# A change to a kernel

A Trainium2 kernel in raw Bass. Each change is traced through the code before it is run; then its result is given, and at the end why.

## The inputs

From the reference program:

~~~python
D_MODEL = 1024
BATCH = 1
SEQ = 256
DEPTH = 2
N_META = 16
DN_HEADS = 4
DN_DK = 128
DN_DV = 128
DN_KEY = DN_HEADS * DN_DK
DN_VAL = DN_HEADS * DN_DV
CONV_W = 4
CHUNK = 64
SA_HEADS = 8
SA_DH = 64
SA_W = SA_HEADS * SA_DH
IDX_HEADS = 8
IDX_DH = 64
K_MAX = 256
Q_BLOCK = 128
ROPE_THETA = 10000.0
MIX_W = DN_VAL + SA_W
N_GROUPS = 4
EXP_PER_GROUP = 8
N_EXPERTS = N_GROUPS * EXP_PER_GROUP
TOP_K_IN_GROUP = 2
D_EXPERT = 256
DEEPNORM_ALPHA = (2.0 * DEPTH) ** 0.25
DEEPNORM_BETA = (8.0 * DEPTH) ** -0.25
SPLIT_SIZES = (DN_KEY, DN_KEY, DN_VAL, DN_VAL, DN_HEADS, DN_HEADS,
               SA_W, SA_W, SA_W, IDX_HEADS * IDX_DH, IDX_DH, IDX_HEADS)
SPLIT_POINTS = tuple(int(s) for s in np.cumsum(SPLIT_SIZES)[:-1])
D_IN_PROJ = int(sum(SPLIT_SIZES))
VALUE_COLS = (2, 8)
F32 = jnp.float32
MEM_LEN = 256
NSA_HEADS = 8
NSA_GROUPS = 2
NSA_HEAD_DIM = 64
CMP_BLOCK = 32
CMP_STRIDE = 16
CMP_HIDDEN = 4 * NSA_HEAD_DIM
SEL_BLOCK = 64
N_SEL = 16
WINDOW = 512
GLA_HEADS = 4
def setup_inputs(seed=0):
    out = dict(first_inputs(seed))
    for name, value in second_inputs(seed + 1).items():
        if name != "x":
            out[name + "_2"] = value
    return out
def setup_inputs(seed=0):
    import zlib
    import numpy as np
    out = dict(_drawn_inputs(seed))
    spreads = {}
    factors = {'dn_norm_g': 5.228,
     'b_grp': 5.007,
     'b_rtr': 4.242,
     'ln_mix_2': 5.64,
     'b_merge_2': 8.0,
     'nsa_q_norm_2': 8.0,
     'nsa_k_norm_2': 8.0,
     'cmp_pe_2': 29.596,
     'gla_b_gate_2': 8.0,
     'gla_norm_2': 8.0,
     'mem_norm_2': 8.0,
     'mem_q_norm_2': 8.0,
     'mem_k_norm_2': 8.0,
     'ln_mlp_2': 3.414}
    for name, (base, spread) in spreads.items():
        noise = np.random.default_rng([zlib.crc32(name.encode()), seed]).standard_normal(out[name].shape)
        drawn = base * np.exp(spread * noise) if base else spread * noise
        out[name] = jnp.asarray(drawn.astype(out[name].dtype))
    for name, factor in factors.items():
        out[name] = (out[name] * factor).astype(out[name].dtype)
    return out
~~~

## The kernel

This version passes the check below. Parts that the changes do not touch are left out, as marked.

~~~python
from contextlib import ExitStack
import numpy as np
import concourse.bass as bass
from concourse import mybir
F32 = mybir.dt.float32
I32 = mybir.dt.int32
ALU = mybir.AluOpType
ACT = mybir.ActivationFunctionType
AX = mybir.AxisListType
P = 128
D = 1024
KT = D // P
# ... lines 13 to 15 left out
T = SEQ + N_META
# ... lines 17 to 20 left out
BLOCKS_GROUP = P // SLOTS_BLOCK
MAX_BLOCKS = EXPERTS + 2 * T // SLOTS_BLOCK
MAX_GROUPS = -(-MAX_BLOCKS // BLOCKS_GROUP)
ALPHA = (2.0 * DEPTH) ** 0.25
# ... lines 25 to 30 stand in the diff
        self.in_slot = [0] * SLOTS
        self.last_in_slot = [None] * SLOTS
        self.chunks = {}
        self.n = 0
    def add(self, name, slot, dmas=1):
        before = self.last_in_slot[slot]
        self.in_slot[slot] += 16 * dmas
        self.chunks[name] = (slot, self.in_slot[slot], None if before is None else before + 1)
        self.last_in_slot[slot] = self.n
        self.n += 1
# ... lines 41 to 44 left out
        before = self.chunks[name][2]
        return None if before is None else (self.used, before)
def constants():
    i = np.arange(P)
    c = {}
    c["ident"] = np.eye(P)
    c["ones"] = np.ones((P, P))
    c["mean_w"] = np.full((P, P), 1.0 / D)
    c["cum"] = i[:, None] <= i[None, :]
    c["incl"] = i[:, None] >= i[None, :]
    lv = [((i[:, None] >> l) == (i[None, :] >> l) + 1) & ((i[:, None] >> l) % 2 == 1) for l in range(7)]
    c["level0"] = lv[0]
# ... lines 57 to 72 stand in the diff
    c["rank4"] = np.broadcast_to(4.0 - np.arange(4), (P, 4))
    c["rank8"] = np.broadcast_to(8.0 - np.arange(8), (P, 8))
    return {k: np.ascontiguousarray(v, np.float32) for k, v in c.items()}
class Buffers:
    pass
def load_constants(nc, ctx, arrays, tag=""):
    buffers = {}
    done = ctx.enter_context(nc.semaphore("constants_loaded" + tag))
    for name, a in arrays.items():
        src = nc.inline_tensor(a, name="c_" + name + tag).ap()
        dst = ctx.enter_context(nc.sbuf_tensor("k_" + name + tag, list(a.shape), F32))
        full = tuple(slice(None) for _ in a.shape)
        nc.sync.dma_start(dst[full], src[full]).then_inc(done, 16)
# ... lines 86 to 88 left out
AHEAD = 3
def load_ahead(nc, m, A, l):
    w_in = A["w_in"].rearrange("l (k p) n -> l p k n", p=P)
    for c in range(AHEAD):
        w = m.W[:, c, :].rearrange("p (k n) -> p k n", k=KT)
        nc.sync.dma_start(w, w_in[l, :, :, 512 * c:512 * c + 512]).then_inc(m.ahead, 16)
def projections(nc, m, l, A, S):
    w_in = A["w_in"].rearrange("l (k p) n -> l p k n", p=P)
    W, ring, ps = m.W, m.ring, m.ps
    plan = [("conv", f"in{c}", 128 * j, 4 * c + j) for c in range(3) for j in range(4)]
# ... lines 99 to 111 stand in the diff
    with nc.Block() as block:
        @block.sync
        def _(sp):
            pr = m.prm
            src = [(0, 48, A["conv_w"].rearrange("l j (t f) -> l (j t) f", f=P)[l]),
# ... lines 117 to 121 left out
            for r0, n, ap in src:
                sp.dma_start(pr[r0:r0 + n, :], ap).then_inc(S["params_loaded"], 16)
            bc = m.rows
            sp.dma_start(bc[:, 0:4], A["a_log"].rearrange("l (a n) -> l a n", a=1)[l].to_broadcast([P, 4])).then_inc(S["rows_loaded"], 16)
            sp.dma_start(bc[:, 4:8], A["dt_bias"].rearrange("l (a n) -> l a n", a=1)[l].to_broadcast([P, 4])).then_inc(S["rows_loaded"], 16)
            sp.dma_start(bc[:, 8:12], A["b_grp"].rearrange("l (a n) -> l a n", a=1)[l].to_broadcast([P, 4])).then_inc(S["rows_loaded"], 16)
            sp.dma_start(bc[:, 12:44], A["b_rtr"].rearrange("l (a n) -> l a n", a=1)[l].to_broadcast([P, 32])).then_inc(S["rows_loaded"], 16)
# ... lines 129 to 136 stand in the diff
                slot = ring.chunks[name][0]
                done = ring.loaded[slot]
                w = W[:, slot, :].rearrange("p (k n) -> p k n", k=KT)
                if c < 8:
                    c0 = 512 * c + (8 if c >= 4 else 0)
                    sp.dma_start(w[:, :, :], w_in[l, :, :, c0:c0 + 512]).then_inc(done, 16)
                else:
                    sp.dma_start(w[:, :, 0:8], w_in[l, :, :, 2048:2056]).then_inc(done, 16)
# ... lines 145 to 162 stand in the diff
                if chunk == "in0":
                    pe.wait_ge(m.ahead, l * (16 * AHEAD) + 16 * AHEAD)
                elif chunk != last_chunk and int(chunk[2:]) >= AHEAD:
                    pe.wait_ge(*ring.arrived(chunk))
                if chunk != last_chunk:
                    last_chunk = chunk
# ... lines 169 to 171 left out
                for k in range(KT):
                    st = dict(start=(k == 0), stop=(k == KT - 1))
                    if kind == "sv":
                        t0, nt = TILES[idx]
                        mm = nc.tensor.matmul(bank[0:nt, 0:512], m.hT[:, k, t0:t0 + nt], w[:, k, :], **st)
                    elif kind == "bai":
                        t0, nt = TILES[idx]
                        mm = nc.tensor.matmul(bank[0:nt, 0:16], m.hT[:, k, t0:t0 + nt], w[:, k, 0:16], **st)
                    else:
                        mm = nc.tensor.matmul(bank[:, 0:T], w[:, k, c0:c0 + P], m.hT[:, k, :], **st)
# ... lines 182 to 202 stand in the diff
                        if idx >= 3:
                            act.wait_ge(S["conv"], idx - 2)
                        nc.scalar.activation(m.xpad[:, idx % 3, 3:3 + T], src[:, 0:T], ACT.Copy).then_inc(S["proj_by_act"], 1)
# ... lines 206 to 221 stand in the diff
            nc.vector.tensor_copy(m.prmT[:, 0:81], ps[7][:, 0:81])
            dve.drain()
            for n, (kind, chunk, c0, idx) in enumerate(plan):
                if kind == "conv":
                    dve.wait_ge(S["proj_by_act"], idx + 1)
                    if idx >= 2:
                        dve.wait_ge(S["conv_silu"], idx - 1)
                    y = m.conv_out[:, idx % 2, :]
                    for j in range(4):
                        x = m.xpad[:, idx % 3, j:j + T]
                        wj = m.prmT[:, 12 * j + idx:12 * j + idx + 1]
                        if j == 0:
                            i = nc.vector.tensor_scalar(y, x, wj, None, ALU.mult)
                        else:
                            i = nc.vector.scalar_tensor_tensor(y, x, wj, y, ALU.mult, ALU.add)
# ... lines 237 to 251 stand in the diff
                    nc.vector.tensor_copy(m.bai[0:nt, idx, :], ps[n % 4][0:nt, 0:16]).then_inc(S["proj_by_dve"], 1)
def delta_rule(nc, m, S, ctx):
    ps = m.ps
    H = 4
    q4, k4, v4 = m.qkvT[:, 0:4, :], m.qkvT[:, 4:8, :], m.qkvT[:, 8:12, :]
    def sb(name, shape):
        return ctx.enter_context(nc.sbuf_tensor(name, shape, F32))
# ... lines 259 to 286 left out
    def over_cols(ap, n, w):
        return ap.unsqueeze(2).to_broadcast([n, H, w])
    def over_heads(ap, n, w):
        return ap.unsqueeze(1).to_broadcast([n, H, w])
# ... lines 291 to 293 left out
    for _, nt in TILES:
        base.append(base[-1] + 5 + levels(nt))
    lev_base = [0]
    for _, nt in TILES:
        lev_base.append(lev_base[-1] + levels(nt) - 1)
    def on_tensor(pe):
# ... lines 300 to 305 left out
        for c, (t0, n) in enumerate(TILES):
# ... lines 307 to 312 left out
            for h in range(H):
                nc.tensor.transpose(ps[0][0:n, h * P:(h + 1) * P], k4[:, h, t0:t0 + n], m.ident[:, :])
            for h in range(H):
                mm = nc.tensor.transpose(ps[1][0:n, h * P:(h + 1) * P], v4[:, h, t0:t0 + n], m.ident[:, :])
# ... lines 317 to 325 left out
            for h in range(H):
                nc.tensor.transpose(ps[4][0:n, h * P:h * P + n], Lm[0:n, h, 0:n], m.ident[0:n, 0:n])
            for h in range(H):
                mm = nc.tensor.transpose(ps[0][0:n, h * P:h * P + n], Am[0:n, h, 0:n], m.ident[0:n, 0:n])
# ... lines 330 to 375 left out
    def on_scalar(act):
# ... lines 377 to 380 left out
        nc.scalar.activation(gt[:, 0, :, :], m.bai[:, :, 0:4], ACT.Exp, scale=-1.0)
# ... lines 382 to 390 left out
        for c, (t0, n) in enumerate(TILES):
# ... lines 392 to 400 left out
            nc.scalar.activation(AT[0:n, :, 0:n], b4(ps[0], n, n), ACT.Copy)
            for v in range(1, levels(n)):
                yield base[c] + 2.2 + v
                act.wait_ge(S["d_LX"], lev_base[c] + v)
                nc.scalar.activation(Pm[0:n, :, 0:n], b4(ps[2], n, n), ACT.Copy)
# ... lines 406 to 408 left out
            nc.scalar.activation(wT[:, :, 0:n], b4(ps[0], P, n), ACT.Copy)
            nc.scalar.activation(u[0:n, :, :], b4(ps[1], n), ACT.Copy)
# ... lines 411 to 413 left out
            nc.scalar.activation(oT[:, :, t0:t0 + n], b4(ps[3], P, n), ACT.Copy)
# ... lines 415 to 423 left out
    def on_vector(dve):
        yield 0
        dve.wait_ge(S["rows_loaded"], 16 * 6)
        a = m.bai[:, :, 4:8]
        nc.vector.tensor_tensor(gt[:, 2, :, :], a, m.rows[:, 4:8].unsqueeze(1).to_broadcast([P, 3, H]), ALU.add)
        nc.vector.memset(St[:, :, :], 0.0)
        nc.vector.tensor_scalar(m.bai[:, :, 0:4], m.bai[:, :, 0:4], -80.0, None, ALU.max)
# ... lines 431 to 440 left out
        nc.vector.scalar_tensor_tensor(gate[:, :, :], gt[:, 2, :, :], -1.0,
                                       gt[:, 1, 0:1, :].to_broadcast([P, 3, H]), ALU.mult, ALU.mult)
# ... lines 443 to 447 left out
        for c, (t0, n) in enumerate(TILES):
# ... lines 449 to 457 left out
            nc.vector.tensor_tensor(egc[0:n, 3, :].unsqueeze(2), GB[0:n, :, n - 1:n], gc[0:n, :].unsqueeze(2), ALU.subtract)
# ... lines 459 to 477 left out
            idn = over_heads(m.ident[0:n, 0:n], n, n)
# ... lines 479 to 512 left out
            nc.vector.tensor_tensor(St[:, :, :], St[:, :, :], eGB[:, :, n - 1:n].to_broadcast([P, H, P]), ALU.mult)
# ... lines 514 to 524 left out
def sparse_attention(nc, m, S, ctx):
    ps = m.ps
    NH = 8
    def sb(name, shape):
        return ctx.enter_context(nc.sbuf_tensor(name, shape, F32))
# ... lines 530 to 544 left out
    def on_tensor(pe):
        for c, (t0, n) in enumerate(TILES):
            ns = t0 + n
            for h in range(NH):
# ... lines 549 to 554 left out
                nc.tensor.matmul(ps[6 + h % 2][0:n, 0:ns], m.iqT[half(h), h // 2, t0:t0 + n], m.ikT[half(h), 0:ns],
                                 start=True, stop=True).then_inc(S["s_idx"], 1)
            for h in range(NH):
# ... lines 558 to 562 left out
                nc.tensor.matmul(ps[6 + h % 2][0:n, 0:ns], m.sqT[half(h), h // 2, t0:t0 + n], m.skT[half(h), h // 2, 0:ns],
# ... lines 564 to 566 left out
            for h in range(NH):
# ... lines 568 to 571 left out
                for j in range(c + 1):
                    s0, w = TILES[j]
                    mm = nc.tensor.transpose(ps[6 + h % 2][0:w, j * P:j * P + n], lg[0:n, h, s0:s0 + w], m.ident[0:n, 0:n])
# ... lines 575 to 579 left out
                for j in range(c + 1):
                    s0, w = TILES[j]
                    mm = nc.tensor.matmul(ps[5][half(h), 0:n], m.sv[0:w, j, h * 64:(h + 1) * 64],
                                          pT[0:w, h % 2, j, 0:n], start=(j == 0), stop=(j == c))
                mm.then_inc(S["s_pv"], 1)
    def on_scalar(act):
        for c, (t0, n) in enumerate(TILES):
# ... lines 587 to 607 left out
            for h in range(NH):
# ... lines 609 to 617 left out
                if h % 2:
                    yield order(c, 27.9 + h)
                    act.wait_ge(S["s_pv"], q + 1)
                    nc.scalar.activation(m.mixT[:, 4 + h // 2, t0:t0 + n], ps[5][:, 0:n], ACT.Copy).then_inc(S["s_out"], 1)
# ... lines 622 to 673 left out
    while any(o is not None for o in order):
# ... lines 675 to 730 left out
def mix_and_route(nc, m, S):
    W, ring, ps = m.W, m.ring, m.ps
    with ExitStack() as ctx:
        def sb(name, shape):
            return ctx.enter_context(nc.sbuf_tensor(name, shape, F32))
# ... lines 736 to 748 left out
        with nc.Block() as block:
            @block.tensor
            def _(pe):
# ... lines 752 to 765 left out
                for c, (t0, n) in enumerate(TILES):
# ... lines 767 to 769 left out
                for c, (t0, n) in enumerate(TILES):
                    for y in range(2):
# ... lines 772 to 774 left out
                        for k in range(4):
                            mm = nc.tensor.transpose(ps[q % 2][0:n, k * P:(k + 1) * P], m.hT[:, 4 * y + k, t0:t0 + n], m.ident[:, :])
                        mm.then_inc(S["r_rows"], 1)
                pe.wait_ge(S["r_masks"], 1)
                for c, (t0, n) in enumerate(TILES):
# ... lines 780 to 787 left out
                for c, (t0, n) in enumerate(TILES):
# ... lines 789 to 793 left out
            def _(act):
                on_act(act, S["n1_centred"])
                for c, (t0, n) in enumerate(TILES):
# ... lines 797 to 800 left out
                    for q in ((0, 1, 2, 3), (4, 5), ())[c]:
# ... lines 802 to 804 left out
                        nc.scalar.activation(rows, ps[q % 2][0:nt, :].rearrange("t (p k) -> t p k", k=KT), ACT.Copy).then_inc(S["r_rows_sb"], 1)
            @block.vector
            def _(dve):
# ... lines 808 to 813 left out
                for c, (t0, n) in enumerate(TILES):
# ... lines 815 to 830 left out
                    g48 = r[0:n, 5, 0:4].unsqueeze(2).to_broadcast([n, 4, 8])
# ... lines 832 to 857 left out
                    for s in range(2):
                        nc.vector.tensor_tensor(pick[0:n, c, s, :].rearrange("p (g e) -> p g e", g=4),
                                                r[0:n, 9, 8 * s:8 * s + 8].unsqueeze(1).to_broadcast([n, 4, 8]), g48, ALU.mult)
# ... lines 861 to 892 left out
def experts(nc, m, l, A, S):
    ring, ps = m.ring, m.ps
# ... lines 895 to 899 left out
    with ExitStack() as ctx:
        def sb(name, shape):
            return ctx.enter_context(nc.sbuf_tensor(name, shape, F32))
# ... lines 903 to 921 left out
        with nc.Block() as block:
            @block.sync
            def _(sp):
                n = groups(sp)
                with sp.Fori(0, n) as g:
                    ids = []
                    for j in range(G):
                        e = sp.value_load(m.table[0:1, bass.ds(g * G + j, 1)], min_val=0, max_val=EXPERTS - 1)
                        ids.append(e)
# ... lines 931 to 939 left out
            def _(pe):
# ... lines 941 to 943 left out
                def gather(count):
                    pe.wait_ge(S["e_sel"], count)
                    for d in range(KT):
                        o = ps[d // 4][:, (d % 4) * P:(d % 4 + 1) * P]
                        for c, (t0, nt) in enumerate(TILES):
# ... lines 949 to 960 left out
                for v in range(4):
                    for c, (t0, nt) in enumerate(TILES):
                        mm = nc.tensor.matmul(ps[4 + v][:, t0:t0 + nt], spread[0:nt, c, v, :], m.ident[0:nt, 0:nt], start=True, stop=True)
                mm.then_inc(S["r_token_row"], 1)
                with pe.Fori(0, n) as g:
# ... lines 966 to 977 left out
                    for f in range(2):
                        mm = nc.tensor.transpose(ps[3][:, f * P:(f + 1) * P], hid[:, f * P:(f + 1) * P], m.ident[:, :])
# ... lines 980 to 994 left out
            def _(act):
                n = groups(act)
                def copy_tokens(g):
                    act.wait_ge(S["e_gather0"], g + 1)
                    nc.scalar.activation(hs[:, 0:4, :], ps[0][:, :].rearrange("p (k s) -> p k s", k=4), ACT.Copy)
# ... lines 1000 to 1002 left out
                with act.Fori(0, n) as g:
# ... lines 1004 to 1009 left out
                    for h in range(2):
                        nc.scalar.activation(y[:, 512 * h:512 * h + 512], ps[4 + h][:, :], ACT.Copy)
# ... lines 1012 to 1014 left out
            def _(dve):
                n = groups(dve)
                dve.drain().then_inc(S["e_y_free"], 2)
                def select():
                    nc.vector.tensor_tensor(eq[:, :, :, :], m.slot_of[:, :, :].unsqueeze(3).to_broadcast([P, 3, 2, P]),
                                            m.count[:, :].unsqueeze(1).unsqueeze(1).to_broadcast([P, 3, 2, P]), ALU.is_equal)
# ... lines 1021 to 1039 left out
                for c, (t0, nt) in enumerate(TILES):
# ... lines 1041 to 1043 left out
                for c, (t0, nt) in enumerate(TILES):
                    nc.vector.tensor_tensor(place[0:nt, c, :, :], place[0:nt, c, :, :], m.pick[0:nt, c, :, :], ALU.mult)
                dve.drain()
                for c, (t0, nt) in enumerate(TILES):
                    nc.vector.tensor_reduce(m.val[0:nt, c, 0:2], place[0:nt, c, :, :], AX.X, ALU.add)
                dve.drain()
                for c, (t0, nt) in enumerate(TILES):
# ... lines 1051 to 1053 left out
                for c, (t0, nt) in enumerate(TILES):
                    nc.vector.tensor_tensor(spread[0:nt, c, :, :], m.ones[0:nt, :].unsqueeze(1).to_broadcast([nt, 4, P]),
                                            m.val[0:nt, c, :].unsqueeze(2).to_broadcast([nt, 4, P]), ALU.mult)
# ... lines 1057 to 1080 left out
                    dve.drain().then_inc(S["e_back"], 1)
                add_parts(n)
                dve.drain()
# ... lines 1084 to 1090 stand in the diff
o_mm o_added n1_ready n1_centred n1_mean n1_squares n1_var n1_rstd n1_done r_logit r_exp_in r_exp r_masks r_rows r_rows_sb r_counts r_ranks r_nb r_starts r_ended r_spread r_token_row r_table
e_up_free e_down_free e_up_in0 e_up_in1 e_up_in2 e_up_in3 e_down_in0 e_down_in1 e_down_in2 e_down_in3
e_sel e_gather0 e_gather1 e_hs0 e_hs1 e_up e_sil e_hid e_turn e_hidT e_down e_y e_y_free e_back e_part n2_ready n2_centred n2_mean n2_squares n2_var n2_rstd""".split()
def clear(nc, signals, ring):
# ... lines 1095 to 1097 left out
def first_block(nc, ps, xT, A, x, meta):
    with ExitStack() as ctx:
        def sb(name, shape):
            return ctx.enter_context(nc.sbuf_tensor(name, shape, F32))
        def sem(name):
            return ctx.enter_context(nc.semaphore(name))
        C = constants()
        start = sem("start")
        m = Buffers()
        m.ps, m.xT = ps, xT
# ... lines 1108 to 1114 stand in the diff
        m.prmT = sb("prmT", [P, 96])
        m.rows = sb("rows", [P, 44])
        m.eps5 = sb("eps5", [P, 1])
        m.eps6 = sb("eps6", [P, 1])
        m.hT = sb("hT", [P, KT, T])
        m.w_route = sb("w_route", [P, KT, 36])
        m.table = ctx.enter_context(nc.sbuf_tensor("table", [1, MAX_GROUPS * BLOCKS_GROUP + 1], I32))
        assert DEPTH == 2
        m.ahead = sem("ahead")
        turned, copied = sem("turned"), sem("copied")
        with nc.sbuf_tensor("x_tok", [P, 3, D], F32) as xt, nc.Block() as block:
# ... lines 1126 to 1133 left out
            def _(pe):
                pe.wait_ge(start, 64)
                for k in range(KT):
                    if k >= 4:
                        pe.wait_ge(copied, k - 3)
                    for c, (t0, n) in enumerate(TILES):
                        mm = nc.tensor.transpose(m.ps[k % 4][:, t0:t0 + n], xt[0:n, c, k * P:(k + 1) * P], m.ident[0:n, 0:n])
                    mm.then_inc(turned, 1)
            @block.vector
            def _(dve):
                nc.vector.memset(m.eps5[:, :], 1e-5)
                nc.vector.memset(m.eps6[:, :], 1e-6)
                for k in range(KT):
# ... lines 1147 to 1155 stand in the diff
        S = signals
        with nc.Fori(0, DEPTH) as l:
            with nc.sbuf_tensor("mixT", [P, 8, T], F32) as m.mixT:
                with ExitStack() as lay:
                    def lsb(name, shape):
                        return lay.enter_context(nc.sbuf_tensor(name, shape, F32))
                    m.qkvT = lsb("qkvT", [P, 12, T])
                    m.zT = lsb("zT", [P, 4, T])
                    m.bai = lsb("bai", [P, 3, 16])
                    m.sqT = lsb("sqT", [P, 4, T])
                    m.skT = lsb("skT", [P, 4, T])
                    m.iqT = lsb("iqT", [P, 4, T])
# ... lines 1168 to 1174 stand in the diff
                        projections(nc, m, l, A, S)
                    linear_and_sparse(nc, m, l, A, S)
                with ExitStack() as lay:
                    def lsb(name, shape):
                        return lay.enter_context(nc.sbuf_tensor(name, shape, F32))
# ... lines 1180 to 1192 left out
        nc.sync.wait_ge(m.ahead, 16 * AHEAD * (DEPTH + 1))
# ... lines 1194 to 1196 left out
N_CMP = (SEQ - 32) // 16 + 1
# ... lines 1198 to 1200 left out
def constants2():
    i = np.arange(P)
    c = {"ident": np.eye(P), "mean_w": np.full((P, P), 1.0 / D), "mean128": np.full((P, P), 1.0 / P)}
    c["mean64"] = (i[:, None] // 64 == i[None, :] // 64) / 64.0
    rot = np.zeros((P, P))
    for h in (0, 64):
        for d in range(8):
            rot[h + d + 8, h + d] = -1.0
            rot[h + d, h + d + 8] = 1.0
    c["rot"] = rot
    t = np.arange(S2)
    qpos = np.stack([i, i + P], 1)
    c["causal_bias"] = np.where(t[None, None, :] <= qpos[:, :, None], 0.0, -BIG)
    ends = np.arange(N_CMP) * 16 + 31
    c["cmp_mask"] = ends[None, None, :] <= qpos[:, :, None]
    c["cmp_bias"] = np.where(c["cmp_mask"], 0.0, -BIG)
    inv = np.power(np.float32(500000.0), -np.arange(8, dtype=np.float32) / np.float32(8)).astype(np.float32)
    c["inv_freq"] = np.where(i % 64 < 16, inv[i % 8], 0.0)[:, None]
    sums = np.zeros((P, 9, P))
    for lv in range(7):
# ... lines 1221 to 1223 left out
        sums[:, lv, :] = np.where(up[None, :], (u >= mid[None, :]) & (u <= i[None, :]), (u > i[None, :]) & (u < mid[None, :]))
# ... lines 1225 to 1227 left out
    pairs = np.zeros((P, 8, P))
    for lv in range(7):
        pairs[:, lv, :] = ((i[None, :] >> lv) == (i[:, None] >> lv) + 1) & ((i[None, :] >> lv) % 2 == 1)
    pairs[:, 7, :] = np.eye(P)
    c["pairs"] = pairs * 64 ** -0.5
    return {k: np.ascontiguousarray(v, np.float32) for k, v in c.items()}
# ... lines 1234 to 1255 left out
class Loads:
    def __init__(self, ring, items):
        self.ring, self.items, self.at = ring, items, 0
    def upto(self, sp, name):
        while True:
            n, dmas = self.items[self.at]
# ... lines 1262 to 1265 left out
            for dst, src in dmas:
                sp.dma_start(dst, src).then_inc(self.ring.loaded[slot], 16)
# ... lines 1268 to 1270 left out
def weights2(nc, m, l, A, ring):
# ... lines 1272 to 1283 left out
    def add(name, slot, dmas):
        ring.add(name, slot, dmas=len(dmas))
        loads[name] = dmas
    s = 0
    def plain(name, c0, n=512, extra=()):
        nonlocal s
        w = view(s % 4, KT)
        dmas = [(w[:, :, 0:n], w_in[l, :, :, c0:c0 + n])]
        dmas += [(w[:, :, a:a + k], w_in[l, :, :, b:b + k]) for a, b, k in extra]
        add(name, s % 4, dmas)
        s += 1
    wq = W[:, 0, :].rearrange("p (k t a d) -> p k t a d", k=KT, t=4, a=2)
    src = A["w_in_2"].rearrange("l (k p) n -> l p k n", p=P)[l, :, :, 0:512].rearrange("p k (a t d) -> p k t a d", a=2, t=4)
    add("q", 0, [(wq[:, :, t, a, :], src[:, :, t, a, :]) for t in range(4) for a in range(2)])
# ... lines 1298 to 1321 left out
    for c in range(2):
        add(f"wo{c}", s % 4, [(view(s % 4, KT), w_out[l, :, :, 512 * c:512 * c + 512])])
        order.append(f"wo{c}")
# ... lines 1325 to 1327 left out
    for c in range(2):
        m.mlp_slots.append((s % 4, (s + 1) % 4))
# ... lines 1330 to 1333 left out
    return Loads(ring, [(n, loads[n]) for n in order])
def project2(nc, m, l, A, S, loads):
    ring, ps, W = m.ring, m.ps, m.W
    plan = [("q", True, ("pair", j), m.raw[:, j, :]) for j in range(4)]
    plan += [("nkv", True, (0, P), m.kcv[:, 0, :]), ("nkv", True, (P, P), m.kcv[:, 1, :]), ("nkv", True, (2 * P, P), m.raw[:, 4, :])]
    plan += [("nkv", False, (3 * P, P), m.vs[:, j, :]) for j in range(2)]
    plan += [("nkw", True, (0, P), m.raw[:, 5, :])]
    plan += [("nkw", False, (P, P), m.vw[:, j, :]) for j in range(2)]
    plan += [("nkw", False, (256, 24), m.ngate[:, j, :]) for j in range(2)]
    plan += [("nkw", True, (280, 16), m.glow[:, :])]
    plan += [("gqk", True, (P * j, P), m.gqk[:, j, :]) for j in range(4)]
    plan += [("gv", False, (0, 512), m.gv[:, j, :]) for j in range(2)]
    plan += [("gr", True, (P * j, P), m.gr[:, j, :]) for j in range(4)]
    plan += [("mq", True, (P * j, P), m.raw[:, 6 + j, :]) for j in range(4)]
    tok = {i: sum(1 for p in plan[:i] if p[0] == plan[i][0] and not p[1] and p[2] == plan[i][2]) for i in range(len(plan)) if not plan[i][1]}
    on_act, on_pe, on_dve = rms_steps(nc, m, (S["p_sq"], S["p_ms"], S["p_rstd"], S["p_done"]), 0)
    def shape(i):
        _, fm, (a, w), _ = plan[i]
        w = P if a == "pair" else w
        return (w, S2) if fm else (P, w)
    with nc.Block() as block:
        @block.sync
        def _(sp):
# ... lines 1357 to 1360 left out
            for r0, n, ap in [(0, 8, v("ln_mix_2")), (8, 24, A["b_merge_2"].rearrange("l b (t f) -> l (b t) f", f=P)[l]),
# ... lines 1362 to 1364 left out
                sp.dma_start(pr[r0:r0 + n, :], ap).then_inc(S["params_loaded"], 16)
            for a in (0, 64):
                sp.dma_start(pr[51:52, a:a + 64], v("nsa_q_norm_2", 64)).then_inc(S["params_loaded"], 16)
                sp.dma_start(pr[52:55, a:a + 64], kn[l, :, :]).then_inc(S["params_loaded"], 16)
# ... lines 1369 to 1373 left out
        def _(pe):
            pe.wait_ge(S["params_loaded"], 16 * 12)
            nc.tensor.transpose(ps[6][:, 0:87], m.prm[0:87, :], m.ident[0:87, 0:87]).then_inc(S["params_turned"], 1)
            on_pe(pe)
            pe.wait_ge(S["p_done"], KT)
            for i, (chunk, fm, (a, w), _) in enumerate(plan):
                wv = W[:, ring.chunks[chunk][0], :].rearrange("p (k n) -> p k n", k=KT)
                if i == 0 or plan[i - 1][0] != chunk:
# ... lines 1382 to 1386 left out
                for k in range(KT):
# ... lines 1388 to 1390 left out
                    elif fm:
# ... lines 1392 to 1396 left out
                if i + 1 == len(plan) or plan[i + 1][0] != chunk:
                    nc.tensor.drain().then_inc(ring.used, 1)
        @block.scalar
        def _(act):
            on_act(act)
            for i in range(1, len(plan), 2):
                act.wait_ge(S["p_mm"], i + 1)
                rows, cols = shape(i)
                nc.scalar.activation(plan[i][3], ps[i % 6][0:rows, 0:cols], ACT.Copy).then_inc(S["p_act"], 1)
        @block.vector
        def _(dve):
            dve.wait_ge(S["params_turned"], 1)
# ... lines 1409 to 1411 left out
            for i in range(0, len(plan), 2):
                dve.wait_ge(S["p_mm"], i + 1)
                rows, cols = shape(i)
                nc.vector.tensor_copy(plan[i][3], ps[i % 6][0:rows, 0:cols]).then_inc(S["p_dve"], 1)
def heads2(nc, m, l, A, S, loads):
    ring, ps, W = m.ring, m.ps, m.W
    with ExitStack() as ctx:
        def sb(name, shape):
            return ctx.enter_context(nc.sbuf_tensor(name, shape, F32))
# ... lines 1421 to 1431 left out
        with nc.Block() as block:
# ... lines 1433 to 1438 left out
            def _(pe):
# ... lines 1440 to 1452 left out
                for j in range(3):
                    nc.tensor.matmul(ps[j][:, :], m.rot[:, :], xs[:, 0, 2 * j:2 * j + 2, :], start=True, stop=False)
                    mm = nc.tensor.matmul(ps[j][:, :], m.ident[:, :], xs[:, 1, 2 * j:2 * j + 2, :], start=False, stop=True)
                mm.then_inc(S["h_rope"], 1)
                pe.wait_ge(S["h_gelu"], 1)
                for x in range(2):
                    for e in range(2):
                        c0 = (2 * x + e) * 32
                        mm = nc.tensor.transpose(ps[7][:, c0:c0 + NC2], gl[:, x, e * P:(e + 1) * P], m.ident[0:NC2, 0:NC2])
# ... lines 1462 to 1476 left out
                nc.tensor.matmul(ps[6][:, 0:N_CMP], m.rot[:, :], kq[:, 3, :], start=True, stop=False)
                nc.tensor.matmul(ps[6][:, 0:N_CMP], m.ident[:, :], kq[:, 4, :], start=False, stop=True).then_inc(S["h_krope"], 1)
            @block.scalar
            def _(act):
# ... lines 1481 to 1492 left out
                for j in range(3):
                    nc.scalar.activation(m.qk[:, 2 * j:2 * j + 2, :], ps[j][:, :].rearrange("p (a t) -> p a t", a=2), ACT.Copy)
                act.wait_ge(S["h_comp"], 1)
                nc.scalar.activation(kq[:, 0, :], ps[3][:, 0:N_CMP], ACT.Copy)
# ... lines 1497 to 1506 left out
            def _(dve):
                dve.wait_ge(S["h_kk"], 64)
                for x in range(2):
                    for g in range(2):
                        base = kk[:, x, g, 0:S2]
                        src = bass.AP(base.tensor, base.offset, [list(base.ap[0]), [2, 16], [16, N_CMP]])
# ... lines 1513 to 1554 left out
def native_sparse(nc, m, S, ctx):
    ps = m.ps
    def sb(name, shape):
        return ctx.enter_context(nc.sbuf_tensor(name, shape, F32))
# ... lines 1559 to 1611 left out
    def on_scalar(act):
# ... lines 1613 to 1616 left out
        for u, (c, g) in enumerate(GROUP):
# ... lines 1618 to 1640 left out
            nc.scalar.activation(m.o_nsa[hs, :, c * P:(c + 1) * P], out_bank[hs, :].rearrange("p (r q) -> p r q", r=4), ACT.Copy).then_inc(S["n_out"], 1)
    def on_vector(dve):
# ... lines 1643 to 1650 left out
        for u, (c, g) in enumerate(GROUP):
            ns = P * (c + 1)
            for r in range(4):
                yield order(u, r + 0.3)
                dve.wait_ge(S["n_logit"], 4 * u + r + 1)
                nc.vector.tensor_tensor(p[:, r, :, 0:ns], ps[r % 2][:, :].rearrange("p (y s) -> p y s", y=2)[:, :, 0:ns],
                                        m.causal_bias[:, c, 0:ns].unsqueeze(1).to_broadcast([P, 2, ns]), ALU.add).then_inc(S["n_bias"], 1)
# ... lines 1658 to 1692 left out
def memory2(nc, m, S, ctx, room):
    ring, ps, W = m.ring, m.ps, m.W
    def sb(name, shape):
        return ctx.enter_context(nc.sbuf_tensor(name, shape, F32))
# ... lines 1697 to 1755 left out
    def on_scalar(act):
# ... lines 1757 to 1773 left out
        for c in range(2):
# ... lines 1775 to 1782 left out
            nc.scalar.activation(m.o_mem[:, :, c * P:(c + 1) * P], B[0][:, :].rearrange("p (h q) -> p h q", h=4), ACT.Copy).then_inc(S["m_out"], 1)
# ... lines 1784 to 1815 left out
def gated_linear(nc, m, S, ctx, room, first):
    ps = m.ps
    def sb(name, shape):
        return ctx.enter_context(nc.sbuf_tensor(name, shape, F32))
# ... lines 1820 to 1880 left out
    def on_scalar(act):
# ... lines 1882 to 1901 left out
        for h in range(4):
            yield END + 1.5 + h
            act.wait_ge(S["g_o"], h + 1)
            nc.scalar.activation(oT[:, h, :], B[h % 2][:, 0:S2], ACT.Copy).then_inc(S["g_o_sb"], 1)
# ... lines 1906 to 1972 left out
    ring, W, bank, b = m.ring, m.W, m.ps[3], MERGED[0]
# ... lines 1974 to 2032 left out
def merge2(nc, m, l, A, S, loads):
    ring, ps, W = m.ring, m.ps, m.W
    with ExitStack() as ctx:
        def sb(name, shape):
            return ctx.enter_context(nc.sbuf_tensor(name, shape, F32))
# ... lines 2038 to 2103 left out
def mlp2(nc, m, l, A, S):
    ring, ps, W = m.ring, m.ps, m.W
# ... lines 2106 to 2111 left out
    with ExitStack() as ctx:
        def sb(name, shape):
            return ctx.enter_context(nc.sbuf_tensor(name, shape, F32))
# ... lines 2115 to 2178 left out
def second_block(nc, ps, xT, A, out):
    with ExitStack() as ctx:
        def sb(name, shape, dt=F32):
            return ctx.enter_context(nc.sbuf_tensor(name, shape, dt))
        def sem(name):
            return ctx.enter_context(nc.semaphore(name))
        C = constants2()
        m = Buffers()
        m.ps, m.xT = ps, xT
        K = load_constants(nc, ctx, C, "2")
        m.ident, m.mean_w, m.mean128, m.mean64 = K["ident"], K["mean_w"], K["mean128"], K["mean64"]
        m.rot, m.causal_bias, m.cmp_mask, m.cmp_bias = K["rot"], K["causal_bias"], K["cmp_mask"], K["cmp_bias"]
# ... lines 2191 to 2199 left out
        m.cos = sb("cos2", [P, S2])
        m.sin = sb("sin2", [P, S2])
# ... lines 2202 to 2207 left out
        with nc.sbuf_tensor("mem_tok", [P, 2, D], F32) as mt, nc.sbuf_tensor("pos_i", [P, S2], I32) as pos_i, \
                nc.sbuf_tensor("ang", [P, 4, S2], F32) as ang, nc.sbuf_tensor("turns", [P, S2], I32) as turns, nc.Block() as block:
            @block.sync
            def _(sp):
                sp.dma_start(mt[:, :, :], A["mem_2"].rearrange("a (t p) d -> p (a t) d", p=P)).then_inc(mem_loaded, 16)
                sp.dma_start(pos_i[:, :], A["positions_2"].to_broadcast([P, S2])).then_inc(pos_loaded, 16)
# ... lines 2214 to 2276 left out
        S = signals
        loaded = [sem(f"loaded2_{i}") for i in range(SLOTS)]
        used = sem("used2")
        with nc.Fori(0, DEPTH) as l:
            ring = m.ring = WeightRing(loaded, used)
            loads = weights2(nc, m, l, A, ring)
            with ExitStack() as lay:
# ... lines 2284 to 2299 left out
                with nc.sbuf_tensor("b_qk", [P, 6, S2], F32) as m.qk:
                    with nc.sbuf_tensor("b_kcv", [P, 2, S2], F32) as m.kcv:
# ... lines 2302 to 2307 left out
        turned, copied, stored = sem("out_turned"), sem("out_copied"), sem("stored")
        with nc.sbuf_tensor("out_tok", [P, 2, D], F32) as ot, nc.Block() as block:
            @block.tensor
            def _(pe):
                for i in range(4):
# ... lines 2313 to 2315 left out
                    mm.then_inc(turned, 1)
            @block.vector
            def _(dve):
                for i in range(4):
                    dve.wait_ge(turned, i + 1)
# ... lines 2321 to 2333 left out
        ps = [ctx.enter_context(nc.psum_tensor(f"bank{i}", [P, 512], F32)) for i in range(8)]
# ... lines 2335 to 2351 left out
~~~

## The check

Each version is built for the chip and then run in the instruction-level simulator with its race detector on. The run must end, and the outputs must be finite and agree with the reference within bounds. A version can fail by a data race, a semaphore race, a deadlock, NaN or inf, wrong values, a read of memory that it has not written, or a refusal by the build. The simulator fills memory that was never written with NaN and refuses most reads of bytes that still belong to an earlier tile. The race detector takes semaphore waits and drains, with what follows from them, as order. Queue order serves between TensorE's matmuls and transposes, except in the row-tile case below; on another engine it does not order a compute instruction's write after an earlier compute instruction's read, whatever the distance. It also counts as data races, when nothing orders them, two engines on one PSUM bank and 32-partition quadrant, reads included; two matmuls from different row tiles of one tiling mode into one bank and quadrant; and two Pool instructions in which different Q7 cores both read or both write the same 16 partitions, the cores being counted from each operand's start partition. A wait on an engine's compute instruction covers its earlier compute instructions. Most reads of SBUF or PSUM bytes last written under another tensor's name are refused, padding included.

## Change 1, to the kernel above

~~~diff
--- before.py
+++ after.py
@@ -25,6 +25,8 @@
 BIG = 1e30
 SLOTS = 4
 SLOT = KT * 512
+PROJ_ORDER = (0, 1, 2, 3, 4, 5, 7, 8, 6)
+SLOT_OF = {c: i % 4 for i, c in enumerate(PROJ_ORDER)}
 class WeightRing:
     def __init__(self, loaded, used):
         self.loaded, self.used = loaded, used
@@ -57,16 +59,10 @@
     c["levelsT"] = np.stack([m.T for m in lv], 1)
     t = np.arange(T)
     c["causal"] = np.stack([(t[None, :] <= (t0 + i)[:, None]) for t0, _ in TILES], 1)
-    rot = np.zeros((P, P))
-    for h in (0, 64):
-        for d in range(32):
-            rot[h + d + 32, h + d] = -1.0
-            rot[h + d, h + d + 32] = 1.0
-    c["rot"] = rot
     inv = (1.0 / (np.float32(10000.0) ** (np.arange(0, 64, 2, dtype=np.float32) / np.float32(64)))).astype(np.float32)
     ang = (t.astype(np.float32)[None, :] * inv[i % 32][:, None]).astype(np.float32)
     c["cos"] = np.cos(ang.astype(np.float64))
-    c["sin"] = np.sin(ang.astype(np.float64))
+    c["sin"] = np.where(i[:, None] % 64 < 32, -1.0, 1.0) * np.sin(ang.astype(np.float64))
     c["before"] = np.arange(EXPERTS)[:, None] < np.arange(EXPERTS)[None, :]
     c["count"] = np.broadcast_to(np.arange(P), (P, P))
     c["slot_id"] = i[:, None]
@@ -99,13 +95,14 @@
     plan += [("z", "in3", 128 * j, j) for j in range(4)]
     plan += [("rope", "in4", 128 * j, j) for j in range(4)]
     plan += [("rope", "in5", 128 * j, 4 + j) for j in range(4)]
-    plan += [("sv", "in6", 0, j) for j in range(3)]
     plan += [("rope", "in7", 128 * j, 8 + j) for j in range(4)]
     plan += [("rope", "in8", 16, 12)]
     plan += [("bai", "in8", 0, j) for j in range(3)]
-    taker = {"conv": "act", "z": "act", "rope": "dve", "sv": "act", "bai": "dve"}
+    plan += [("sv", "in6", 0, j) for j in range(3)]
+    taker = {"conv": "act", "z": "act", "rope": "act", "sv": "act", "bai": "dve"}
     rope_dst = [m.sqT[:, j, :] for j in range(4)] + [m.skT[:, j, :] for j in range(4)] + \
                [m.iqT[:, j, :] for j in range(4)] + [m.ikT[:, :]]
+    turned = [(m.sqT[:, :, :], 4), (m.skT[:, :, :], 8), (m.iqT[:, :, :], 12), (m.ikT[:, :].unsqueeze(1), 13)]
     def taken(n):
         who = taker[plan[n][0]]
         return (S["proj_by_act"] if who == "act" else S["proj_by_dve"]), sum(taker[p[0]] == who for p in plan[:n + 1])
@@ -129,8 +126,21 @@
             for name, c0, n in (("w_grp", 0, 4), ("w_rtr", 4, 32)):
                 sp.dma_start(m.w_route[:, :, c0:c0 + n],
                                A[name].rearrange("l (k p) n -> l p k n", p=P)[l]).then_inc(S["rows_loaded"], 16)
-            for c in range(AHEAD, 9):
+            def swap(r):
+                x, landed = turned[r]
+                w = x.shape[1]
+                sp.wait_ge(S["rope_in"], landed)
+                if r >= 2:
+                    sp.wait_ge(S["rope_out"], r - 1)
+                for h in (0, 64):
+                    for a in (0, 32):
+                        sp.dma_start(m.rope_tmp[h + a:h + a + 32, r % 2, 0:w, :], x[h + 32 - a:h + 64 - a, :, :]).then_inc(S["rope_swapped"], 16)
+            for c in (3, 4, 5, 7, 8, 6):
                 name = f"in{c}"
+                if c == 8:
+                    swap(0)
+                if c == 6:
+                    swap(1)
                 free = ring.freed(name)
                 if free:
                     sp.wait_ge(*free)
@@ -145,18 +155,13 @@
                     sp.dma_start(w[:, :, 8:16], w_in[l, :, :, 4168:4176]).then_inc(done, 16)
                     sp.dma_start(w[:, :, 16:80], w_in[l, :, :, 4104:4168]).then_inc(done, 16)
                     sp.dma_start(w[:, :, 80:144], w_in[l, :, :, 4104:4168]).then_inc(done, 16)
+            swap(2)
+            swap(3)
         @block.tensor
         def _(pe):
             pe.wait_ge(S["params_loaded"], 16 * 6)
             nc.tensor.transpose(ps[7][:, 0:81], m.prm[0:81, :], m.ident[0:81, 0:81]).then_inc(S["params_turned"], 1)
-            def rope_mm(r):
-                pe.wait_ge(S["rope_in"], r + 1)
-                if r >= 2:
-                    pe.wait_ge(S["rope_out"], r - 1)
-                o = ps[4 + r % 2][:, 0:T]
-                nc.tensor.matmul(o, m.rot[:, :], m.rope_tmp[:, r % 2, 0, :], start=True, stop=False)
-                nc.tensor.matmul(o, m.ident[:, :], m.rope_tmp[:, r % 2, 1, :], start=False, stop=True).then_inc(S["rope_mm"], 1)
-            last_chunk, ropes = None, []
+            last_chunk = None
             for n, (kind, chunk, c0, idx) in enumerate(plan):
                 slot = ring.chunks[chunk][0]
                 w = W[:, slot, :].rearrange("p (k n) -> p k n", k=KT)
@@ -182,21 +187,14 @@
                 mm.then_inc(S["proj"], 1)
                 if n + 1 == len(plan) or plan[n + 1][1] != chunk:
                     nc.tensor.drain().then_inc(ring.used, 1)
-                if ropes:
-                    rope_mm(ropes.pop())
-                if kind == "rope":
-                    ropes.append(idx)
         @block.scalar
         def _(act):
-            convs, ropes, seen = [], [], 0
+            convs = []
             def silu(i):
                 act.wait_ge(S["conv"], i + 1)
                 nc.scalar.activation(m.qkvT[:, i, :], m.conv_out[:, i % 2, :], ACT.Silu).then_inc(S["conv_silu"], 1)
-            def rope_evac(r):
-                act.wait_ge(S["rope_mm"], r + 1)
-                nc.scalar.activation(rope_dst[r], ps[4 + r % 2][:, 0:T], ACT.Copy).then_inc(S["rope_out"], 1)
             for n, (kind, chunk, c0, idx) in enumerate(plan):
-                if kind in ("conv", "z", "sv"):
+                if kind != "bai":
                     act.wait_ge(S["proj"], n + 1)
                     src = ps[n % 4]
                     if kind == "conv":
@@ -206,16 +204,15 @@
                         convs.append(idx)
                     elif kind == "z":
                         nc.scalar.activation(m.zT[:, idx, :], src[:, 0:T], ACT.Silu).then_inc(S["proj_by_act"], 1)
+                    elif kind == "rope":
+                        nc.scalar.activation(rope_dst[idx], src[:, 0:T], ACT.Copy).then_inc(S["proj_by_act"], 1)
+                        act.drain().then_inc(S["rope_in"], 1)
                     else:
                         nt = TILES[idx][1]
                         nc.scalar.activation(m.sv[0:nt, idx, :], src[0:nt, 0:512], ACT.Copy).then_inc(S["proj_by_act"], 1)
                 if len(convs) > 1 or (convs and kind != "conv"):
                     silu(convs.pop(0))
-                if ropes:
-                    rope_evac(ropes.pop())
-                if kind == "rope":
-                    ropes.append(idx)
-            assert not convs and not ropes
+            assert not convs
         @block.vector
         def _(dve):
             dve.wait_ge(S["params_turned"], 1)
@@ -237,15 +234,16 @@
                         if j < 3:
                             dve.drain()
                     i.then_inc(S["conv"], 1)
-                elif kind == "rope":
-                    dve.wait_ge(S["proj"], n + 1)
-                    if idx >= 2:
-                        dve.wait_ge(S["rope_mm"], idx - 1)
-                    src = ps[n % 4][:, 0:T]
-                    nc.vector.tensor_tensor(m.rope_tmp[:, idx % 2, 0, :], src, m.sin[:, :], ALU.mult)
-                    i = nc.vector.tensor_tensor(m.rope_tmp[:, idx % 2, 1, :], src, m.cos[:, :], ALU.mult)
-                    i.then_inc(S["rope_in"], 1)
-                    dve.drain().then_inc(S["proj_by_dve"], 1)
+                elif kind == "rope" and idx in (3, 7, 11, 12):
+                    r = (3, 7, 11, 12).index(idx)
+                    x, landed = turned[r]
+                    w = x.shape[1]
+                    swapped = m.rope_tmp[:, r % 2, 0:w, :]
+                    dve.wait_ge(S["rope_swapped"], 64 * (r + 1))
+                    nc.vector.tensor_tensor(swapped, swapped, m.sin[:, :].unsqueeze(1).to_broadcast([P, w, T]), ALU.mult)
+                    nc.vector.tensor_tensor(x, x, m.cos[:, :].unsqueeze(1).to_broadcast([P, w, T]), ALU.mult)
+                    dve.drain()
+                    nc.vector.tensor_tensor(x, x, swapped, ALU.add).then_inc(S["rope_out"], 1)
                 elif kind == "bai":
                     dve.wait_ge(S["proj"], n + 1)
                     nt = TILES[idx][1]
@@ -1084,7 +1082,7 @@
                 nc.vector.tensor_copy(m.hT[:, :, :], m.yT[:, :, :])
                 dve.drain().then_inc(S["n2_ready"], 1)
                 on_dve(dve, S["n2_centred"])
-SEMS1 = """params_loaded params_turned rows_loaded proj proj_by_act proj_by_dve rope_in rope_mm rope_out conv conv_silu
+SEMS1 = """params_loaded params_turned rows_loaded proj proj_by_act proj_by_dve rope_in rope_swapped rope_out conv conv_silu
 d_squares d_norms d_ln d_rnorm d_normed d_gin d_gexp d_gcum d_gc d_dif d_decay d_kv d_kk d_LA d_LAT d_X d_Y d_LX d_P d_PY d_YP
 d_wu d_wu_sb d_wS d_vnew d_oS d_oT d_state d_osq d_onorm d_ornorm
 s_idx s_rel s_acc s_logit s_logit_sb s_max s_exp s_den s_prob s_pT s_pT_sb s_pv s_out
@@ -1108,7 +1106,7 @@
         K = load_constants(nc, ctx, C)
         m.ident, m.ones, m.mean_w, m.cum = K["ident"], K["ones"], K["mean_w"], K["cum"]
         m.incl, m.level0, m.levelsT = K["incl"], K["level0"], K["levelsT"]
-        m.causal, m.rot, m.cos, m.sin = K["causal"], K["rot"], K["cos"], K["sin"]
+        m.causal, m.cos, m.sin = K["causal"], K["cos"], K["sin"]
         m.rank4, m.rank8, m.before, m.count, m.slot_id = K["rank4"], K["rank8"], K["before"], K["count"], K["slot_id"]
         m.W = sb("W", [P, SLOTS, SLOT])
         m.prm = sb("prm", [P, P])
@@ -1147,9 +1145,8 @@
                     dve.wait_ge(turned, k + 1)
                     nc.vector.tensor_copy(m.hT[:, k, :], m.ps[k % 4][:, 0:T]).then_inc(copied, 1)
         ring = m.ring = WeightRing([sem(f"loaded{i}") for i in range(SLOTS)], sem("used"))
-        for c in range(8):
-            ring.add(f"in{c}", c % 4, dmas=int(c >= AHEAD))
-        ring.add("in8", 0, dmas=4)
+        for c in PROJ_ORDER:
+            ring.add(f"in{c}", SLOT_OF[c], dmas=4 if c == 8 else int(c >= AHEAD))
         ring.add("out0", 1)
         ring.add("out1", 2)
         signals = {name: sem(name) for name in SEMS1}
@@ -1168,7 +1165,7 @@
                     m.ikT = lsb("ikT", [P, T])
                     m.sv = lsb("sv", [P, 3, 512])
                     with nc.sbuf_tensor("xpad", [P, 3, 3 + T], F32) as m.xpad, nc.sbuf_tensor("conv_out", [P, 2, T], F32) as m.conv_out, \
-                            nc.sbuf_tensor("rope_tmp", [P, 2, 2, T], F32) as m.rope_tmp:
+                            nc.sbuf_tensor("rope_tmp", [P, 2, 4, T], F32) as m.rope_tmp:
                         nc.vector.memset(m.xpad[:, :, 0:3], 0.0)
                         nc.vector.memset(m.bai[:, :, :], 0.0)
                         nc.vector.drain()
~~~

### Trace

1. The hunks, in order.
- `PROJ_ORDER` and `SLOT_OF` are new: chunk order 0,1,2,3,4,5,7,8,6, with slots 0,1,2,3,0,1,2,3,0.
- Constants: `rot` is gone, and `sin` is negative on rows with `i % 64 < 32`.
- Plan: `sv` moves last, `rope` is taken by ACT, and `turned` lists four (tensor, threshold) pairs.
- SP: `swap(r)` issues four DMAs from x into `rope_tmp[..., r % 2, 0:w, :]` and increments `rope_swapped`.
- PE: `rope_mm` on banks 4 and 5 is removed.
- ACT: it copies rope results to `rope_dst` and drains with `rope_in`.
- DVE: four grouped rotations wait on `rope_swapped` and increment `rope_out`.
- Names: `rope_mm` becomes `rope_swapped`; the `m.rot` assignment goes.
- Ring registration follows `PROJ_ORDER`; `rope_tmp` grows to [P,2,4,T].

2. Ring slots. Do the arrivals and frees still match? `ring.add` runs in `PROJ_ORDER`, and the plan consumes chunks in that order, so `used` counts agree. Slot 3 holds in3 (16), then in8 (16+64=80). Slot 0 holds in0 (0), in4 (16), in6 (32). Slot 1 has in5 at 16 and out0 at 32; slot 2 has in7 at 16 and out1 at 32. Frees: in4 `used>=1`, in5 2, in7 3, in8 4, in6 5, out0 6, out1 7. Each names the chunk that last held the slot. Column starts still come from c, so in6 reads 3080 and in7 reads 3592. Closed.

3. Sign of the rotation. The old form gave out[d] = x[d]cos − x[d+32]sin and out[d+32] = x[d+32]cos + x[d]sin. In `x[h + 32 - a:h + 64 - a, :, :]`, a=0 sends rows h+32..h+63 to h..h+31, and a=32 sends rows h..h+31 to h+32..h+63. `sin` is −1 times on the low half and +1 on the high half. Since `inv[i % 32]` is equal on both halves, the result is the same formula. Values close if the order is right.

4. Banks and taker counts. The plan has conv n=0..11, z 12..15, rope 16..28, bai 29..31, sv 32..34. `taken` counts proj_by_act over conv, z, rope and sv, each of which increments it once; proj_by_dve counts only bai, three times. Conv comes first, so DVE's `proj_by_act, idx + 1` still names the right copy. The PE wait that frees a bank is in left-out lines 169 to 171; `taken` itself matches the new increments.

5. Deadlock. Could SP stall a load that PE needs? Before in8, SP waits in `swap(0)` for `rope_in>=4`, which needs in4, loaded earlier. Before in6, `swap(1)` needs `rope_in>=8`, from in5, also loaded. `swap(2)` needs `rope_in>=12` (in7) and `rope_out>=1`; `swap(3)` needs 13 (in8) and `rope_out>=2`. DVE's four waits at idx 3, 7, 11, 12 follow the same sequence, and bai comes after. The sv products can wait for ACT and bai takers, neither of which needs sv. No cycle appears.

6. Data into the swap. ACT copies into `rope_dst[idx]`, then `act.drain().then_inc(S["rope_in"], 1)`. The drain makes the copy complete before the count, and thresholds 4, 8, 12, 13 match sqT, skT, iqT, ikT. All of x is written over [P,w,T], including ikT with both halves from the two loads of in8. The DMA read is ordered after the write.

7. Reuse of `rope_tmp`. r=2 overwrites half 0 after `rope_out>=1`, and r=3 overwrites half 1 after `rope_out>=2`. The increment is on the final add, which reads `swapped` last. Between the two multiplies and the add there is `dve.drain()`. In-place operands have equal shapes, [P,4,T] or [P,1,T], in SBUF and starting at partition 0. Legal for DVE.

8. The count on `rope_swapped`. DVE waits `64 * (r + 1)`; each swap gives 4 × 16 = 64. Does a value of 64 mean that swap 0's four DMAs landed? That holds only if nothing from swap 1 can add before then. SP issues swap 0 at `rope_in>=4`, then waits `used>=4`, issues in8's loads, and in `swap(1)` waits `sp.wait_ge(S["rope_in"], landed)` with landed=8. The other guard is `if r >= 2:`, so r=1 skips `rope_out`. `rope_in` 5..8 come from ACT copying in5, and for those copies ACT waits for `proj` only, never for a swap or for `rope_out`. PE's in5 products likewise depend on bank takers on ACT, not on DVE's rotation. So nothing orders swap 0's completion before swap 1's issue.

9. Could one queue's order rescue that? The Trainium skill's DMA page says completion is not FIFO per issuing engine. It also says that two DMAs in flight sharing one semaphore can let a wait pass before the earlier one has fully landed, and asks for one semaphore per in-flight slot. Here up to eight DMAs, 128 counts, can be in flight on `rope_swapped` while DVE waits for 64. Three DMAs of swap 0 (48) plus one of swap 1 (16) reach 64. DVE would then multiply `rope_tmp[:, 0]` with 32 rows possibly not landed, and overwrite sqT while the DMA may still read it.

10. The later trips. `swap(2)` waits `rope_out>=1`, which by intent covers swap 0 but not swap 1, so the wait for 128 can also be met by swap 2's increments. `swap(3)` waits `rope_out>=2`, leaving swap 2 open against 192. Only the last wait, 256, is the full total. Three of the four waits are therefore ambiguous. Contrast `params_loaded` and `rows_loaded`, waited at totals, and `loaded[slot]`, where the next load into the slot waits for `used`.

11. Remaining places. `rope_swapped` is in `SEMS1`, so it exists, and its last value is awaited before the block ends. `rope_tmp` grows 2·2·272·4 = 4352 bytes per partition, less 512 for `rot`; the total cannot be formed from the printed lines, and the growth is small. `m.rot` in the second block comes from `constants2`. No printed line of the first block still uses it.

12. Weighing. Arithmetic, slots, deadlock and reuse all close. The fault is the shared `rope_swapped`, where the wait for 64 can be met by increments of two swaps that nothing orders. It exists on every schedule as missing order, though stale bytes would appear only on some. The DVE access resting on that wait is a consequent data race, but the first thing met is the ambiguous wait itself. The forecast is a semaphore race.

Verdict before the run: it fails with a semaphore race (chance of passing: 13 in 100).

### Result

The version failed with a semaphore race.

~~~text
SemaphoreRace: SP (I-251) increments semaphore 117:rope_swapped from 64 to 80 and is not ordered after DVE (I-835)'s wait for it >= 64, which can be met by SP (I-229) (incremented it to 16), SP (I-230) (incremented it to 32), SP (I-231) (incremented it to 48), SP (I-232) (incremented it to 64) and also by SP (I-230) (incremented it to 32), SP (I-231) (incremented it to 48), SP (I-232) (incremented it to 64) and this update: on hardware the wait may pass after either.
~~~

## Trying a fix

Steps 8 to 10 found this: the update from 64 to 80 by SP (I-251) is swap 1's first arrival, unordered against DVE (I-835)'s wait for 64. Each swap must be issued after the preceding rotation; waiting on `rope_out` supplies that without another semaphore.

~~~diff
--- before.py
+++ after.py
@@ -131,6 +131,6 @@
                 w = x.shape[1]
                 sp.wait_ge(S["rope_in"], landed)
-                if r >= 2:
-                    sp.wait_ge(S["rope_out"], r - 1)
+                if r >= 1:
+                    sp.wait_ge(S["rope_out"], r)
                 for h in (0, 64):
                     for a in (0, 32):
~~~

Rotation r - 1 increments `rope_out` to r only after its own wait on `rope_swapped`, so every increment of swap r now follows that wait, for 64, 128 and 192 alike. The new risk is a cycle, since in6 loads after `swap(1)`; but rotation 0 needs only swap 0, and the later rotations need no `sv` result. Swaps no longer overlap rotations. A fault hidden behind the first one remains the larger doubt. Chance of passing: 90 in 100.

The patched version passed the check.

The run confirms the missing order, on the simulator; the patched version was not run on a chip. It cures the fault with more order than needed. "Each swap must be issued after the preceding rotation" is too strong: following that rotation's wait suffices. "needs only swap 0" omits the conv steps before rotation 0. Given up: each of swaps 1 to 3 beside the rotation before it, and with it the use of two `rope_tmp` halves at once; in6's load now waits for rotation 0 too.

## Why change 1 failed

The deciding rule is the Trainium skill's, on its DMA page: DMAs in flight that share a semaphore can fill each other's count. An increment that the wait did not count is safe when it is ordered after the wait, or after the increments that the wait counted; swap 1's were ordered after neither.

Before the change no DMA stood in the rotation: `rope_in` was raised by DVE and `rope_mm` by PE, each once per rotation from one engine.

A chip could be harmed: that page reports stale partitions on trn2 from such a shared count. This kernel on a chip: not run.

The trace in hindsight. Step 8 decided it: the wait for 64, with swap 1 not held by `rope_out`. Step 9's sum is the message's second way of meeting the wait. Step 4 left the PE bank wait to unprinted lines. Step 10's ambiguity at 128 and 192 follows from the code, but the failing run stopped at 64; the patched version lacks it, since each swap now waits for the preceding rotation. The pass also bears on steps 2, 5 and 11. For the simulator it settles slots and space, which the patch leaves alone. Freedom from deadlock it shows for the patched version, whose waits are stricter in `swap` and unchanged elsewhere, so the looser waits of the failing version could add no cycle.

To carry over. When a change issues groups of DMAs on one semaphore with rising wait values, check that each group is issued only after a wait for the previous group's total has passed, be it the consumer's or the issuing engine's own; otherwise give each group that can be in flight its own semaphore.
